# A change to a kernel

A Trainium2 kernel in Tile. Each change is traced through the code before it is run; then its result is given, and at the end why.

## The inputs

From the reference program:

~~~python
D_MODEL = 1024
BATCH = 1
SEQ = 256
DEPTH = 1
CHUNK = 64
Q_BLOCK = 128
N_MEM = 256
MIX_WIDTH = D_MODEL
FOX_WIDTH = MIX_WIDTH // 2
HGRN_WIDTH = MIX_WIDTH - FOX_WIDTH
FOX_HEAD_DIM = 64
FOX_HEADS = FOX_WIDTH // FOX_HEAD_DIM
HGRN_KEY_DIM = 128
HGRN_HEADS = HGRN_WIDTH // HGRN_KEY_DIM
HGRN_VAL_DIM = HGRN_WIDTH // HGRN_HEADS
X_HEADS = 4
X_HEAD_DIM = D_MODEL // X_HEADS
D_FF = 4 * D_MODEL
EPS = 1e-6
SPLITS = (FOX_WIDTH, FOX_WIDTH, FOX_WIDTH, FOX_HEADS, HGRN_WIDTH, HGRN_WIDTH, HGRN_WIDTH, HGRN_WIDTH)
IN_COLS = sum(SPLITS)
MEM_TOKENS = 256
N_MEM_HEADS = 4
DH_MEM = 128
MEM_WIDTH = N_MEM_HEADS * DH_MEM
N_DIFF_HEADS = 8
DH_DIFF = 64
DIFF_Q_WIDTH = N_DIFF_HEADS * 2 * DH_DIFF
DIFF_V_WIDTH = N_DIFF_HEADS * 2 * DH_DIFF
POOL_WINDOWS = (2, 4, 8, 16)
POOL_GROUPS = len(POOL_WINDOWS)
POOL_GROUP_WIDTH = 128
POOL_WIDTH = POOL_GROUPS * POOL_GROUP_WIDTH
N_BRANCHES = 3
D_FF_2 = 2816
CONV_WIDTH = 3
NORM_EPS = 1e-6
_drawn_inputs = setup_inputs
def setup_inputs(seed=0):
    out = dict(first_inputs(seed))
    for name, value in second_inputs(seed + 1).items():
        if name != "x":
            out[name + "_2"] = value
    return out
def setup_inputs(seed=0):
    import zlib
    import numpy as np
    out = dict(_drawn_inputs(seed))
    spreads = {}
    factors = {'norm_mix_g': 2.892,
     'hgrn_lb_logits': 8.0,
     'hgrn_norm_g': 5.323,
     'norm_x_g': 8.0,
     'norm_mem_g': 8.0,
     'lambda_q1_2': 64.0,
     'lambda_k1_2': 3.225,
     'lambda_q2_2': 22.04,
     'norm_mem_2': 8.0,
     'conv_b_2': 3.411,
     'norm_ff_g': 8.0,
     'lambda_k2_2': 8.0,
     'subln_g_2': 8.0,
     'pool_scale_2': 8.0}
    for name, (base, spread) in spreads.items():
        noise = np.random.default_rng([zlib.crc32(name.encode()), seed]).standard_normal(out[name].shape)
        drawn = base * np.exp(spread * noise) if base else spread * noise
        out[name] = __import__('jax').numpy.asarray(drawn.astype(out[name].dtype))
    for name, factor in factors.items():
        out[name] = (out[name] * factor).astype(out[name].dtype)
    return out
~~~

## The kernel

This version passes the check below. Parts that the changes do not touch are left out, as marked.

~~~python
from contextlib import ExitStack
import numpy as np
import concourse.bass as bass
import concourse.tile as tile
from concourse import mybir
from concourse.masks import make_identity
from concourse._compat import with_exitstack
F32 = mybir.dt.float32
F32R = mybir.dt.float32r
BF16 = mybir.dt.bfloat16
U8 = mybir.dt.uint8
AF = mybir.ActivationFunctionType
ALU = mybir.AluOpType
AX = mybir.AxisListType
P = 128
T = 256
D = 1024
EPS = 1e-6
NEG = -1e30
LEVELS = (1, 2, 4, 8, 16, 32)
N_RAW = 3
N_SPLIT = 6
HALVES = (slice(0, 512), slice(512, D))
TILES = (slice(0, P), slice(P, 3 * P))
class Granule:
    def __init__(self, src, nk, ncol, by_col):
        self.src, self.nk, self.ncol, self.by_col = src, nk, ncol, by_col
        self.raw, self.parts = None, [None, None]
@with_exitstack
def two_blocks(ctx: ExitStack, tc: tile.TileContext, a: dict, out: bass.AP):
    nc = tc.nc
    ctx.enter_context(tc.manual_schedule(engines={mybir.EngineType.PE}))
    const = ctx.enter_context(tc.tile_pool(name="const", bufs=1))
    wraw = ctx.enter_context(tc.tile_pool(name="wraw", bufs=N_RAW))
    wspl = ctx.enter_context(tc.tile_pool(name="wspl", bufs=N_SPLIT))
    gpool = ctx.enter_context(tc.tile_pool(name="gpool", bufs=2))
    ppool = ctx.enter_context(tc.tile_pool(name="ppool", bufs=2))
    small = ctx.enter_context(tc.tile_pool(name="small", bufs=16))
    psum = ctx.enter_context(tc.tile_pool(name="psum", bufs=2, space=bass.MemoryType.PSUM))
    V, S, G, PE = nc.vector, nc.scalar, nc.gpsimd, nc.tensor
    uid = [0]
    def nm(base):
        uid[0] += 1
        return f"{base}_{uid[0]}"
    h = const.tile([P, 2, D], F32, name="h")
    xh = const.tile([P, 8, T], F32, name="xh")
    xl = const.tile([P, 8, T], F32, name="xl")
    mh = const.tile([P, 8, T], F32, name="mh")
    ml = const.tile([P, 8, T], F32, name="ml")
    eh = const.tile([P, 8, T], F32, name="eh")
    el = const.tile([P, 8, T], F32, name="el")
    R = [const.tile([P, 2048], F32, name=f"r{i}") for i in range(6)]
    XT, MT, ME = (xh, xl), (mh, ml), (eh, el)
    def mm_t():
        return psum.tile([P, 512], F32, tag="mm", name=nm("mm"))
    def tp_t():
        return psum.tile([P, 512], F32, tag="tp", name=nm("tp"))
    def s_t():
        return psum.tile([P, 512], F32, tag="s", name=nm("s"), bufs=4)
    def sm_t():
        return small.tile([P, 8], F32, tag="sm", name=nm("sm"))
    def p_t():
        return ppool.tile([P, 768], F32, tag="P", name=nm("P"))
    def pt_t():
        return ppool.tile([P, 768], F32, tag="PT", name=nm("PT"))
    def r32(ap):
        return ap.bitcast(F32R)
    def gain(name):
        g = gpool.tile([P, D], F32, tag="g", name=nm("g"))
        ap = a[name]
        row = ap if len(ap.shape) == 2 else ap.rearrange("(o d) -> o d", o=1)
        nc.sync.dma_start(g, row.to_broadcast([P, D]))
        return g
    stream = []
    prog = []
    later = []
    at_dma, at_split, n_used = [0], [0], [0]
    def feed():
        while at_dma[0] < len(stream) and at_split[0] >= 2 * (at_dma[0] - N_RAW + 1):
            g = stream[at_dma[0]]
            g.raw = wraw.tile([P, g.nk, g.ncol], F32, tag="w", name=nm("w"))
            src = g.src.rearrange("(k p) c -> p k c", p=P)
            if at_dma[0]:
                nc.sync.dma_start(g.raw, src)
            else:
                for c in (slice(0, P), slice(P, 2 * P)):
                    nc.sync.dma_start(g.raw[:, :, c], src[:, :, c])
            at_dma[0] += 1
    def split_next(pieces=None, low=V):
        g, i = stream[at_split[0] // 2], at_split[0] % 2
        if g.by_col:
            c = g.ncol // 2
            src, shape = g.raw[:, :, i * c:(i + 1) * c], [P, g.nk, c]
        else:
            k = g.nk // 2
            src, shape = g.raw[:, i * k:(i + 1) * k, :], [P, k, g.ncol]
        hi = wspl.tile(shape, F32R, tag="wh", name=nm("wh"))
        lo = wspl.tile(shape, F32R, tag="wl", name=nm("wl"))
        g.parts[i] = (hi, lo)
        at_split[0] += 1
        if pieces is None:
            S.copy(hi, src)
            low.tensor_tensor(lo, src, hi.bitcast(F32), op=ALU.subtract)
        else:
            k = g.nk // 2
            for p in (np.s_[:, 0:k, :], np.s_[:, k:, :]):
                def piece(p=p):
                    S.copy(hi[p], src[p])
                    G.tensor_tensor(lo[p], src[p], hi[p].bitcast(F32), op=ALU.subtract)
                pieces.append(piece)
        feed()
    def pump(lead=N_SPLIT - 1):
        if at_split[0] < 2 * len(stream) and at_split[0] < n_used[0] + lead:
            split_next()
    def part(g, i, low=V):
        while g.parts[i] is None:
            assert at_split[0] < n_used[0] + N_SPLIT
            split_next(low=low)
        return g.parts[i]
    def release():
        n_used[0] += 1
    def place(fn, gran=None, pieces=()):
        if gran is not None:
            stream.append(gran)
        prog.append((fn, list(pieces)))
    def run(units, at=None):
        at = at or {}
        for i, (fn, gran) in enumerate(units):
            place(fn, gran, at.get(i, ()))
    def do(*pieces):
        prog.append((None, list(pieces)))
    def emit():
        for fn, pieces in prog:
            evac = fn() if fn is not None else None
            todo = later[:]
            later.clear()
            for f in todo:
                f()
            if fn is not None:
                pump()
            if evac is not None:
                evac()
            for f in pieces:
                f()
    def then(*fns):
        def go():
            fns[0]()
            if fns[1:]:
                then(*fns[1:])
        later.append(go)
    def mm3(o, lh, ll, rh, rl, first, last):
        PE.matmul(o, lh, rh, start=first, stop=False)
        PE.matmul(o, lh, rl, start=False, stop=False)
        PE.matmul(o, ll, rh, start=False, stop=last)
    def a_units(src, xt, evac, nk=8):
        g = Granule(src, nk, 2048 // nk, True)
        st = {}
        def block(o, b, w, c):
            for k in range(nk):
                mm3(o[:, b * T:(b + 1) * T], w[0][:, k, c], w[1][:, k, c],
                    r32(xt[0][:, k, :]), r32(xt[1][:, k, :]), k == 0, k == nk - 1)
        def unit(i):
            w = part(g, i)
            if nk == 8:
                if i == 0:
                    st["o"] = mm_t()
                block(st["o"], i, w, slice(0, P))
                release()
                return (lambda: evac(0, st["o"])) if i else None
            else:
                o = mm_t()
                for b in range(2):
                    block(o, b, w, slice(b * P, (b + 1) * P))
                release()
                return lambda: evac(i, o)
        return [(lambda: unit(0), g), (lambda: unit(1), None)]
    def b_part(w, xt, t, k0, o, first, last):
        tok = slice(t * P, (t + 1) * P)
        for k in range(2):
            mm3(o, r32(xt[0][:, k0 + k, tok]), r32(xt[1][:, k0 + k, tok]), w[0][:, k, :], w[1][:, k, :],
                first and k == 0, last and k == 1)
    def b_units(src, xt, evac):
        gs_ = [Granule(src[kq * 512:(kq + 1) * 512, :], 4, 512, False) for kq in range(2)]
        st = {}
        def unit(i):
            if i == 0:
                st["o"] = [mm_t(), mm_t()]
            w = part(gs_[i // 2], i % 2)
            for t in range(2):
                b_part(w, xt, t, 2 * i, st["o"][t], i == 0, i == 3)
            release()
            def ev():
                for t in range(2):
                    evac(t, st["o"][t])
            return ev if i == 3 else None
        return [(lambda i=i: unit(i), gs_[i // 2] if i % 2 == 0 else None) for i in range(4)]
    def cols(w, c0, g):
        return w[:, c0 + g * 256:c0 + (g + 1) * 256]
    def ev_to(dst, scale=None):
        def ev(i, o):
            if scale is None:
                V.tensor_copy(dst, o)
            else:
                S.mul(dst, o, scale)
        return ev
    def grid(w, c0, n, dst, scale=None, xt=XT):
        u = []
        for g in range(n):
            u += a_units(cols(w, c0, g), xt, ev_to(dst[:, g * 512:(g + 1) * 512], scale))
        return u
    def rows(w, c0, n, dst, xt=XT):
        u = []
        for i in range(n):
            u += b_units(w[:, c0 + i * 512:c0 + (i + 1) * 512], xt,
                         lambda t, o, i=i: (V.tensor_copy if t else S.copy)(dst[:, t, i * 512:(i + 1) * 512], o))
        return u
    half = const.tile([P, 1], F32, name="half")
    one = const.tile([P, 1], F32, name="one")
    def power(v, n):
        r = sm_t()
        G.tensor_tensor(r[:, :n], v[:, :n], half.to_broadcast([P, n]), op=ALU.pow)
        return r
    def square(src, acc, eng=S):
        junk = small.tile([P, 512], BF16, tag="junk", name=nm("junk"), bufs=2)
        if eng is S:
            S.activation(junk, src, AF.Square, scale=1.0 / 32, accum_out=acc)
        else:
            V.scalar_tensor_tensor(junk, src, 1.0 / 1024, src, op0=ALU.mult, op1=ALU.mult, accum_out=acc)
    def rstd_row(ss):
        v = sm_t()
        V.tensor_scalar(v[:, 0:1], ss[:, 0:1], ss[:, 1:2], EPS, op0=ALU.add, op1=ALU.add)
        return power(v, 1)
    def scale_row(dst, src, r, g):
        for n in range(2):
            V.scalar_tensor_tensor(dst[:, HALVES[n]], src[:, HALVES[n]], r[:, 0:1], g[:, HALVES[n]],
                                   op0=ALU.mult, op1=ALU.mult)
    def xn_half(t):
        return R[4][:, t * D:(t + 1) * D]
    def split_to(dst, sl, src, scale=None):
        hi, lo = dst
        if scale is None:
            S.copy(r32(hi[sl]), src)
            V.tensor_tensor(r32(lo[sl]), src, hi[sl], op=ALU.subtract)
        else:
            S.activation(r32(hi[sl]), src, AF.Copy, scale=scale)
            V.scalar_tensor_tensor(r32(lo[sl]), src, scale, hi[sl], op0=ALU.mult, op1=ALU.subtract)
    def turn_rows(xn, t, dst, tile=tp_t):
        for c in range(2):
            o = tile()
            for k in range(4):
                kk = 4 * c + k
                PE.transpose(o[:, k * P:(k + 1) * P], xn[:, kk * P:(kk + 1) * P], ident)
            split_to(dst, np.s_[:, 4 * c:4 * c + 4, t * P:(t + 1) * P],
                     o.rearrange("p (k t) -> p k t", k=4))
    def turn_causal(pm):
        o = tp_t()[:, 0:384]
        for i in range(3):
            PE.transpose(o[:, i * P:(i + 1) * P], pm[:, i * P:(i + 1) * P], ident)
        return o
    def causal_exp(s, bias):
        nmx, sums = sm_t(), sm_t()
        pm = p_t().rearrange("p (e c) -> p e c", e=2)
        for e in range(2):
            for i in range(2):
                j = 2 * e + i
                V.tensor_tensor_reduce(pm[:, e, TILES[i]], s[e][:, TILES[i]], bias[:, (1 - i) * P:T], -1.0, 3e38,
                                       ALU.add, ALU.min, nmx[:, j:j + 1])
        for e in range(2):
            for i in range(2):
                j = 2 * e + i
                S.activation(pm[:, e, TILES[i]], pm[:, e, TILES[i]], AF.Exp, bias=nmx[:, j:j + 1], scale=-1.0,
                             accum_out=sums[:, j:j + 1])
        return pm, sums
    def full_softmax(s):
        nmx, sums, rs = sm_t(), sm_t(), sm_t()
        V.tensor_reduce(nmx[:, 0:2], s, axis=AX.X, op=ALU.max, negate=True)
        pm = p_t()[:, 0:512].rearrange("p (t m) -> p t m", t=2)
        for t in range(2):
            S.activation(pm[:, t, :], s[:, t, :], AF.Exp, bias=nmx[:, t:t + 1], accum_out=sums[:, t:t + 1])
        def norm():
            V.reciprocal(rs[:, 0:2], sums[:, 0:2])
            for t in range(2):
                V.tensor_scalar(pm[:, t, :], pm[:, t, :], rs[:, t:t + 1], None, op0=ALU.mult)
        then(norm)
        return pm
    def turn_full(pm):
        o = tp_t()
        for m in range(2):
            for t in range(2):
                PE.transpose(o[:, m * T + t * P:m * T + (t + 1) * P], pm[:, t, m * P:(m + 1) * P], ident)
        pt = pt_t()[:, 0:512]
        S.copy(pt, o)
        return pt.rearrange("p (m t) -> p m t", m=2)
    class Heads:
        def __init__(self, score, turn, pv):
            self.f, self.p, self.t = (score, turn, pv), {}, {}
        def S(self, i):
            def go():
                self.p[i] = self.f[0](i)
            return go
        def T(self, i):
            def go():
                self.t[i] = self.f[1](self.p.pop(i))
            return go
        def V(self, i):
            def go():
                self.f[2](i, self.t.pop(i))
            return go
    class Tail:
        def __init__(self, t, o, g):
            self.t, self.o, self.g, self.ss = t, o, g, sm_t()
            self.h, self.x = h[:, t, :], xn_half(t)
        def half(self, n):
            hn = self.h[:, HALVES[n]]
            V.tensor_tensor(hn, self.o[n], hn, op=ALU.add)
            self.sum_times(hn, n)
        def sum_times(self, src, n):
            square(src, self.ss[:, n:n + 1])
            if n:
                self.r = rstd_row(self.ss)
            self.times(src, n, 0)
        def times(self, src, n, i):
            V.tensor_tensor(self.x[:, HALVES[n]], src, self.g[i][:, HALVES[n]], op=ALU.mult)
        def scale(self, dst, r):
            for n in range(2):
                V.tensor_scalar(dst[:, HALVES[n]], self.x[:, HALVES[n]], r[:, 0:1], None, op0=ALU.mult)
        def renorm(self):
            ss = sm_t()
            for n in range(2):
                square(self.h[:, HALVES[n]], ss[:, n:n + 1])
            r = rstd_row(ss)
            for n in range(2):
                self.times(self.h[:, HALVES[n]], n, 1)
            self.scale(self.x, r)
        def finish(self):
            self.scale(self.x, self.r)
        def turn(self):
            turn_rows(self.x, self.t, XT)
    class BlockEnd(Tail):
        def finish(self):
            self.scale(self.h, self.r)
            self.renorm()
    class PostNorm(Tail):
        def half(self, n):
            self.sum_times(self.o[n], n)
        def scale(self, dst, r):
            V.tensor_scalar(dst[:, HALVES[0]], self.x[:, HALVES[0]], r[:, 0:1], None, op0=ALU.mult)
            S.mul(dst[:, HALVES[1]], self.x[:, HALVES[1]], r[:, 0:1])
        def add(self, c):
            V.scalar_tensor_tensor(self.h[:, c], self.x[:, c], self.r[:, 0:1], self.h[:, c],
                                   op0=ALU.mult, op1=ALU.add)
        def finish(self):
            for n in range(2):
                self.add(HALVES[n])
            self.renorm()
    class Last(PostNorm):
        def finish(self):
            oout = out[0].rearrange("(t p) d -> p t d", p=P)
            for q in range(4):
                c = slice(q * 256, (q + 1) * 256)
                if q < 3:
                    self.add(c)
                else:
                    S.mul(self.x[:, c], self.x[:, c], self.r[:, 0:1])
                    G.tensor_tensor(self.h[:, c], self.x[:, c], self.h[:, c], op=ALU.add)
                nc.sync.dma_start(oout[:, self.t, c], self.h[:, c])
    def end_stage(tails, close, fill, lead=None):
        def first():
            for _ in range(2):
                pump(N_SPLIT)
            close(0)()
            tails()[0].finish()
        def second():
            close(1)()
            tails()[1].finish()
        do(first)
        do(second)
        if lead is not None:
            lead(0, lambda: tails()[1].turn())
            lead(1, None)
        else:
            run(fill, {2 * t: [lambda t=t: tails()[t].turn()] for t in range(2)})
    def out_stage(src, xt, tail, gains, fill=(), at=None, lead=None):
        at = at or {}
        held = (2, 3) if lead is not None else ()
        st = {}
        gr = {(n, kq): Granule(src[kq * 512:(kq + 1) * 512, HALVES[n]], 4, 512, False)
              for n in range(2) for kq in range(2)}
        def unit0(i):
            if i == 0:
                st["o"] = [[s_t(), s_t()] for _ in range(2)]
                st["g"] = gains()
                st["tails"] = [tail(t, st["o"][t], st["g"]) for t in range(2)]
            w = part(gr[0, i // 2], i % 2)
            for t in range(1 if i in held else 2):
                b_part(w, xt, t, 2 * i, st["o"][t][0], i == 0, i == 3)
            if i not in held:
                release()
            if i == 3:
                for t in range(1 if held else 2):
                    st["tails"][t].half(0)
        for i in range(4):
            place(lambda i=i: unit0(i), gr[0, i // 2] if i % 2 == 0 else None, at.get(i, ()))
        stream.extend(gr[1, kq] for kq in range(2))
        def close(t):
            def go():
                for n, j in ([(0, j) for j in held] if t else []) + [(1, j) for j in range(4)]:
                    if held and (t, n, j) == (1, 1, 3):
                        st["tails"][0].turn()
                    b_part(part(gr[n, j // 2], j % 2), xt, t, 2 * j, st["o"][t][n], j == 0, j == 3)
                    if t == 1:
                        release()
                    if t == 1 and n == 0 and j == 3:
                        st["tails"][t].half(0)
                st["tails"][t].half(1)
            return go
        end_stage(lambda: st["tails"], close, fill, lead)
    def ffn(ng, up, w_down, tail, gains, fill=(), hold=2, ahead=2):
        st = {}
        ups = [up(i) for i in range(ng)]
        gr = [Granule(w_down[i * 256:(i + 1) * 256, :], 2, D, False) for i in range(ng)]
        def start():
            st["o"] = [[s_t(), s_t()] for _ in range(2)]
            st["g"] = gains()
            st["tails"] = [tail(t, st["o"][t], st["g"]) for t in range(2)]
        def down(i, k, t, n):
            w, y = part(gr[i], k), ups[i][1]
            tok = slice(t * P, (t + 1) * P)
            mm3(st["o"][t][n], r32(y[0][:, k, tok]), r32(y[1][:, k, tok]),
                w[0][:, 0, HALVES[n]], w[1][:, 0, HALVES[n]], i == 0 and k == 0, i == ng - 1 and k == 1)
        def unit(i, k):
            for t in range(2):
                for n in range(2):
                    down(i, k, t, n)
            release()
        for i in range(-ahead, ng):
            if i == 0:
                do(start)
            if i + ahead < ng:
                run(ups[i + ahead][0])
            if i < 0:
                continue
            if i < ng - hold:
                for k in range(2):
                    place(lambda i=i, k=k: unit(i, k), gr[i] if k == 0 else None)
            else:
                stream.append(gr[i])
        def close(t):
            def go():
                for n in range(2):
                    for i in range(ng - hold, ng):
                        for k in range(2):
                            down(i, k, t, n)
                            if t == 1 and n == 1:
                                release()
                    st["tails"][t].half(n)
            return go
        end_stage(lambda: st["tails"], close, fill)
    ident = const.tile([P, P], F32, name="ident")
    causal = const.tile([P, T], BF16, name="causal")
    dist = const.tile([P, T], F32, name="dist")
    lvl = const.tile([P, 512], U8, name="lvl")
    sel = const.tile([P, 8], F32, name="sel")
    nF = const.tile([P, T], F32, name="nF")
    vt = const.tile([P, 190], F32, name="vt")
    lamv = const.tile([P, 4, 64], F32, name="lamv")
    lam = const.tile([P, 4], F32, name="lam")
    lbc = const.tile([P, 8], F32, name="lbc")
    fbias = const.tile([8, 1], F32, name="fbias")
    cnt = const.tile([P, 4, 16], F32, name="cnt")
    pw = const.tile([P, 4, P], F32, name="pw")
    wfh = const.tile([P, 64], F32, name="wfh")
    wfl = const.tile([P, 64], F32, name="wfl")
    nlam = lam[:, 2:3]
    pool_scale = vt[:, 8:12]
    conv_b = vt[:, 12:56]
    conv_w = (vt[:, 102:146], vt[:, 146:190], vt[:, 56:100])
    hgrn_g = vt[:, 100:101]
    subln_g = vt[:, 101:102]
    w_in = a["w_in"][0]
    def start():
        xin = a["x"][0].rearrange("(t p) d -> p t d", p=P)
        grow = R[5][0:8, 0:P]
        nc.sync.dma_start(grow, a["norm_mix_g"][0].rearrange("(k p) -> k p", p=P))
        for t in range(2):
            nc.sync.dma_start(h[:, t, :], xin[:, t, :])
        feed()
        V.memset(half, -0.5)
        V.memset(one, 1.0)
        make_identity(nc, ident)
        g = const.tile([P, 8], F32, name="g8")
        o = mm_t()[:, 0:P]
        for _ in range(12):
            PE.matmul(o, ident, ident, start=True, stop=True)
        go = mm_t()[:, 0:8]
        PE.transpose(go, grow, ident[0:8, 0:8])
        o = [x.rearrange("p (k t) -> p k t", k=2) for x in (s_t(), s_t(), s_t(), s_t(), tp_t(), tp_t())]
        o = [o[k][:, 0, :] for k in range(6)] + [o[k][:, 1, :] for k in (2, 3)]
        def scale(t, n, r):
            x = xn_half(t)[:, HALVES[n]]
            if n > t:
                S.mul(x, h[:, t, HALVES[n]], r[:, 0:1])
            else:
                V.tensor_scalar(x, h[:, t, HALVES[n]], r[:, 0:1], None, op0=ALU.mult)
        ss = [sm_t(), sm_t()]
        for n in range(2):
            square(h[:, 0, HALVES[n]], ss[0][:, n:n + 1], (S, V)[n])
        r0 = rstd_row(ss[0])
        scale(0, 0, r0)
        for n in range(2):
            square(h[:, 1, HALVES[n]], ss[1][:, n:n + 1], (S, V)[n])
        scale(0, 1, r0)
        r1 = rstd_row(ss[1])
        for n in range(2):
            scale(1, n, r1)
        V.tensor_copy(g, go)
        for t in range(2):
            for k in range(8):
                PE.transpose(o[k][:, t * P:(t + 1) * P], xn_half(t)[:, k * P:(k + 1) * P], ident)
        st1 = ppool.tile([P, 768], F32, tag="P", name="st1")
        st2 = ppool.tile([P, 768], F32, tag="P", name="st2")
        nc.sync.dma_start(st1[0:8, :P], a["hgrn_lb_logits"].rearrange("l (c p) -> (l c) p", p=P))
        nc.sync.dma_start(st1[8:12, :P], a["pool_scale_2"][0].rearrange("(c p) -> c p", p=P))
        nc.sync.dma_start(st1[12:56, :P], a["conv_b_2"][0].rearrange("(c p) -> c p", p=P))
        nc.sync.dma_start(st1[56:100, :P], a["conv_w_2"][0, 2].rearrange("(c p) -> c p", p=P))
        nc.sync.dma_start(st1[100:101, :P], a["hgrn_norm_g"])
        nc.sync.dma_start(st1[101:102, :P], a["subln_g_2"])
        nc.sync.dma_start(st2[0:88, :P], a["conv_w_2"][0, 0:2].rearrange("l (c p) -> (l c) p", p=P))
        lvlf = ppool.tile([P, 768], F32, tag="PT", name="lvlf")
        wf = ppool.tile([P, 768], F32, tag="PT", name="wf")[:, 0:64]
        pieces = []
        for _ in range(2):
            split_next(pieces)
        for p in pieces[0:2]:
            p()
        for k in range(8):
            split_to(XT, np.s_[:, k, :], o[k], g[:, k:k + 1])
            if k in (3, 5):
                pieces[k // 2 + 1]()
        def vectors():
            pv = tp_t()
            PE.transpose(pv[:, 0:102], st1[0:102, :P], ident[0:102, 0:102])
            PE.transpose(pv[:, 102:190], st2[0:88, :P], ident[0:88, 0:88])
            V.tensor_copy(vt, pv[:, 0:190])
            lb, oml, lbt, lbm = sm_t(), sm_t(), sm_t(), sm_t()
            V.tensor_tensor(lbm[:, 0:4], vt[:, 0:4], vt[:, 4:8], op=ALU.max)
            V.tensor_tensor(lbt[:, 0:4], vt[:, 0:4], lbm[:, 0:4], op=ALU.subtract)
            V.tensor_tensor(lbt[:, 4:8], vt[:, 4:8], lbm[:, 0:4], op=ALU.subtract)
            S.activation(lb, lbt, AF.Exp)
            V.tensor_tensor(oml[:, 0:4], lb[:, 0:4], lb[:, 4:8], op=ALU.add)
            V.reciprocal(oml[:, 4:8], oml[:, 0:4])
            V.tensor_tensor(lbc[:, 0:4], lb[:, 0:4], oml[:, 4:8], op=ALU.mult)
            V.tensor_scalar(lbc[:, 4:8], lbc[:, 0:4], -1.0, 1.0, op0=ALU.mult, op1=ALU.add)
        def tables():
            V.tensor_copy(lvl, lvlf[:, 0:512])
            V.tensor_scalar(causal, dist, -1000.0, NEG, op0=ALU.is_lt, op1=ALU.mult)
            V.tensor_copy(r32(wfh), wf)
            V.tensor_tensor(r32(wfl), wf, wfh, op=ALU.subtract)
            V.tensor_tensor(r32(sel), ident[:, 0:8], ident[:, 32:40], op=ALU.add)
            G.memset(nF, 0.0)
            G.memset(attn, 0.0)
        def load_tables():
            nc.sync.dma_start(lvlf[:, 0:512], a["c_lvl"])
            with nc.allow_non_contiguous_dma("eight columns"):
                nc.sync.dma_start(wf.rearrange("p (k c) -> p k c", k=8),
                                  w_in[:, 1536:1544].rearrange("(k p) c -> p k c", p=P))
            nc.sync.dma_start(fbias, a["fox_f_bias"].rearrange("o h -> h o"))
            nc.sync.dma_start(dist, a["c_dist"])
        def load_later():
            for i, n in enumerate(("lambda_q1_2", "lambda_q2_2", "lambda_k1_2", "lambda_k2_2")):
                nc.sync.dma_start(lamv[:, i, :], a[n].to_broadcast([P, 64]))
            nc.sync.dma_start(cnt, a["c_cnt"])
            nc.sync.dma_start(pw, a["pool_w_2"][0].rearrange("g c d -> c g d"))
        def difference():
            V.tensor_tensor(lamv[:, 0:2, :], lamv[:, 0:2, :], lamv[:, 2:4, :], op=ALU.mult)
            V.tensor_reduce(lam[:, 0:2], lamv[:, 0:2, :], axis=AX.X, op=ALU.add)
            S.activation(lam[:, 0:2], lam[:, 0:2], AF.Exp)
            V.tensor_tensor(nlam, lam[:, 1:2], lam[:, 0:1], op=ALU.subtract)
            V.tensor_scalar(nlam, nlam, -0.2, None, op0=ALU.add)
        start.vectors, start.tables, start.difference = vectors, tables, difference
        start.load_tables, start.load_later = load_tables, load_later
    def start_in_order():
        with tc.manual_schedule():
            start()
    do(start_in_order)
    f_, q_ = R[0][:, 0:1024], R[0][:, 1024:2048]
    k_, gs = R[1][:, 0:1024], R[1][:, 1024:2048]
    fq = R[2][:, 0:1024].rearrange("p (j t) -> p j t", j=4)
    fk = R[2][:, 1024:2048].rearrange("p (j t) -> p j t", j=4)
    fv = R[3][:, 0:1024].rearrange("p (t c) -> p t c", t=2)
    gi = R[3][:, 1024:2048].rearrange("p (t c) -> p t c", t=2)
    attn = R[4][:, 0:1024]
    def ev_gf(g):
        def ev(i, o):
            s = slice(g * 512, (g + 1) * 512)
            S.activation(f_[:, s], o, AF.Sigmoid)
            def rest():
                for b in range(2):
                    j = 2 * g + b
                    sj = slice(j * T, (j + 1) * T)
                    V.tensor_scalar(f_[:, sj], f_[:, sj], lbc[:, 4 + j:5 + j], lbc[:, j:j + 1],
                                    op0=ALU.mult, op1=ALU.add)
                G.tensor_scalar(k_[:, s], f_[:, s], -1.0, 1.0, op0=ALU.mult, op1=ALU.add)
            then(rest)
        return ev
    def ev_silu(dst):
        def ev(i, o):
            S.activation(dst, o, AF.Silu)
        return ev
    Tl = {1: f_}
    off = 1024
    for b in (2, 4, 8, 16, 32, 64):
        n = 1024 // b
        Tl[b] = R[4][:, off:off + n]
        off += n
    offd = R[0][:, 0:512]
    def chunks():
        return [(c * 4 + j, slice(j * T + c * P, j * T + (c + 1) * P)) for c in range(2) for j in range(4)]
    def later_blocks(b):
        s = s_t()
        for i, x in chunks():
            q2 = q_[:, x].rearrange("p (n two h) -> p n two h", two=2, h=b)[:, :, 1, :]
            o = s[:, i * 64:(i + 1) * 64].rearrange("p (n h) -> p n h", h=b)
            if b == 64:
                PE.matmul(o[0:64, 0, :], k_[:, x.start:x.start + 64], q2[:, 0, :], start=True, stop=True)
            else:
                PE.matmul(o, k_[:, x], q2, start=True, stop=True)
        return s
    def decay(b):
        n = 512 // b
        f = "p (n two h) -> p n two h"
        tv = Tl[b].rearrange("p (n two) -> p n two", two=2)
        qr = q_.rearrange(f, two=2, h=b)[:, :, 1, :]
        kl = k_.rearrange(f, two=2, h=b)[:, :, 0, :]
        V.tensor_tensor(qr, qr, tv[:, :, 0:1].to_broadcast([P, n, b]), op=ALU.mult)
        V.tensor_tensor(kl, kl, tv[:, :, 1:2].to_broadcast([P, n, b]), op=ALU.mult)
        if b < 64:
            V.tensor_tensor(Tl[2 * b].unsqueeze(2), tv[:, :, 0:1], tv[:, :, 1:2], op=ALU.mult)
    def at_c(c):
        return attn[:, c * 512:(c + 1) * 512]
    def lev_diag():
        s = [s_t(), s_t()]
        for i, x in chunks():
            PE.matmul(s[i // 4][:, i % 4 * P:(i % 4 + 1) * P], k_[:, x], q_[:, x], start=True, stop=True)
        V.tensor_tensor(q_, q_, f_, op=ALU.mult)
        f = "p (g t) -> p g t"
        for c in range(2):
            V.copy_predicated(at_c(c).rearrange(f, g=4), lvl[:, 384:512].unsqueeze(1).to_broadcast([P, 4, P]),
                              s[c].rearrange(f, g=4))
    def lev(i):
        b = LEVELS[i]
        n = 64 // b
        s = later_blocks(b)
        decay(b)
        av = attn.rearrange("p (g n two h) -> p g n two h", g=8, two=2, h=b)[:, :, :, 1, :]
        sv = s.rearrange("p (g n h) -> p g n h", g=8, h=b)
        mask = lvl[:, 64 * i:64 * (i + 1)].rearrange("p (n h) -> p n h", h=b)
        if b == 1:
            V.copy_predicated(av[:, :, :, 0], mask[:, :, 0].unsqueeze(1).to_broadcast([P, 8, n]), sv[:, :, :, 0])
        else:
            V.copy_predicated(av, mask.unsqueeze(1).to_broadcast([P, 8, n, b]), sv)
    def lev64():
        s = later_blocks(64)
        decay(64)
        V.tensor_copy(attn.rearrange("p (g t) -> p g t", g=8)[0:64, :, 64:P],
                      s[0:64, :].rearrange("p (g t) -> p g t", g=8))
    def lev128():
        s = s_t()
        for j in range(4):
            PE.matmul(s[:, j * P:(j + 1) * P], k_[:, j * T:j * T + P], q_[:, j * T + P:(j + 1) * T],
                      start=True, stop=True)
        S.copy(offd, s)
    levels = [lev_diag] + [lambda i=i: lev(i) for i in range(6)] + [lev64, lev128]
    def h_out(c):
        def go():
            o = s_t()
            for j in range(4):
                oj = o[:, j * P:(j + 1) * P]
                js = slice(j * P, (j + 1) * P)
                if c == 1:
                    PE.matmul(oj, offd[:, js], gi[:, 0, js], start=True, stop=False)
                PE.matmul(oj, at_c(c)[:, js], gi[:, c, js], start=(c == 0), stop=True)
            ss, v = sm_t(), sm_t()
            sq = pt_t()[:, 0:512]
            S.activation(sq, o, AF.Square)
            f = "p (j v) -> p j v"
            st = {}
            def sums():
                V.tensor_reduce(ss[:, 0:4], sq.rearrange(f, j=4), axis=AX.X, op=ALU.add)
                V.tensor_scalar(v[:, 0:4], ss[:, 0:4], 1.0 / P, EPS, op0=ALU.mult, op1=ALU.add)
                st["r"] = power(v, 4)
            def scale():
                V.tensor_tensor(at_c(c).rearrange(f, j=4), o.rearrange(f, j=4),
                                st["r"][:, 0:4].unsqueeze(2).to_broadcast([P, 4, P]), op=ALU.mult)
                G.tensor_tensor(at_c(c), at_c(c), gs[:, c * 512:(c + 1) * 512], op=ALU.mult)
            then(sums, scale)
        return go
    def h_turn(c):
        def go():
            o = tp_t()
            for j in range(4):
                PE.transpose(o[:, j * P:(j + 1) * P], at_c(c)[:, j * P:(j + 1) * P], ident)
            split_to(MT, np.s_[:, 4:8, c * P:(c + 1) * P], o.rearrange("p (k t) -> p k t", k=4), hgrn_g)
        return go
    def forget():
        o = tp_t()[0:8, 0:T]
        wh, wl = (r32(x).rearrange("p (k c) -> p k c", k=8) for x in (wfh, wfl))
        for k in range(8):
            mm3(o, wh[:, k, :], wl[:, k, :], r32(xh[:, k, :]), r32(xl[:, k, :]), k == 0, k == 7)
        z = R[3][0:8, 0:768].rearrange("p (i t) -> p i t", i=3)
        V.tensor_scalar(z[:, 0, :], o, fbias, None, op0=ALU.add)
        V.tensor_scalar(z[:, 1, :], z[:, 0, :], -1.0, None, op0=ALU.mult)
        V.tensor_tensor(z[:, 1, :], z[:, 0, :], z[:, 1, :], op=ALU.min)
        V.tensor_scalar(z[:, 0, :], z[:, 0, :], 0.0, None, op0=ALU.min)
        S.activation(z[:, 1, :], z[:, 1, :], AF.Exp)
        S.activation(z[:, 1, :], z[:, 1, :], AF.Ln, bias=one[0:8, :])
        def cum():
            V.tensor_tensor(z[:, 0, :], z[:, 1, :], z[:, 0, :], op=ALU.subtract)
            V.memset(z[:, 1, :], 0.0)
            V.tensor_tensor_scan(z[:, 2, :], z[:, 0, :], z[:, 1, :], 0.0, op0=ALU.add, op1=ALU.add)
            V.tensor_copy(r32(nF[0:8, :]), z[:, 2, :])
            V.tensor_tensor(r32(nF[32:40, :]), z[:, 2, :], nF[0:8, :], op=ALU.subtract)
        then(cum)
    def fox_scores(p):
        s = [s_t(), s_t()]
        for t in range(2):
            tile = TILES[t]
            for e in range(2):
                pr = slice(64 * e, 64 * e + 64)
                PE.matmul(s[e][:, tile], fq[pr, p, t * P:(t + 1) * P], fk[pr, p, 0:(t + 1) * P],
                          start=True, stop=False)
            for e in range(2):
                hd = 2 * p + e
                sh = r32(sel[:, hd:hd + 1]).to_broadcast([P, P])
                PE.matmul(s[e][:, tile], sh, r32(nF[:, 0:(t + 1) * P]), start=False, stop=True)
        pm, sums = causal_exp(s, causal)
        def norm():
            rs = sm_t()
            V.reciprocal(rs[:, 0:4], sums[:, 0:4])
            for e in range(2):
                for i in range(2):
                    eng = V if i else G
                    eng.tensor_scalar(pm[:, e, TILES[i]], pm[:, e, TILES[i]], rs[:, 2 * e + i:2 * e + i + 1], 1.0,
                                      op0=ALU.mult, op1=ALU.mult)
        then(norm)
        return pm
    def fox_turn(pm):
        pt = pt_t().rearrange("p (e c) -> p e c", e=2)
        for e in range(2):
            o = turn_causal(pm[:, e, :])
            if e:
                V.tensor_copy(pt[:, e, :], o)
            else:
                S.copy(pt[:, e, :], o)
        return pt
    def fox_pv(p, pt):
        o = tp_t()[:, 0:T]
        for e in range(2):
            hd = 2 * p + e
            oe = o[64 * e:64 * e + 64, :]
            vs = slice(hd * 64, hd * 64 + 64)
            PE.matmul(oe[:, 0:P], fv[:, 0, vs], pt[:, e, 0:P], start=True, stop=True)
            PE.matmul(oe[:, P:T], fv[:, 0, vs], pt[:, e, P:T], start=True, stop=False)
            PE.matmul(oe[:, P:T], fv[:, 1, vs], pt[:, e, T:3 * P], start=False, stop=True)
        split_to(MT, np.s_[:, p, :], o)
    def mem_rows(name, gname, tmp, tile=tp_t):
        xs = [tmp[:, t * D:(t + 1) * D] for t in range(2)]
        st = {}
        def load():
            src = a[name][0].rearrange("(t p) d -> p t d", p=P)
            st["g"] = gain(gname)
            for t in range(2):
                nc.sync.dma_start(xs[t], src[:, t, :])
        def sums(t):
            def go():
                ss = sm_t()
                for n in range(2):
                    square(xs[t][:, HALVES[n]], ss[:, n:n + 1])
                def mean():
                    st["r"] = rstd_row(ss)
                then(mean, lambda: scale_row(xs[t], xs[t], st["r"], st["g"]))
            return go
# ... lines 783 to 808 left out
    def x_scores(hd):
        s = s_t().rearrange("p (t m) -> p t m", t=2)
        for t in range(2):
            for c in range(2):
                j = 2 * hd + c
                PE.matmul(s[:, t, :], xq[:, j, t * P:(t + 1) * P], xkT[:, j, :], start=(c == 0), stop=(c == 1))
        return full_softmax(s)
    def x_pv(hd, pt):
        o = tp_t()
        for c in range(2):
            cs = slice(hd * 256 + c * P, hd * 256 + (c + 1) * P)
            for m in range(2):
                PE.matmul(o[:, c * T:(c + 1) * T], xv[:, m, cs], pt[:, m, :], start=(m == 0), stop=(m == 1))
        split_to(MT, np.s_[:, 2 * hd:2 * hd + 2, :], o.rearrange("p (c t) -> p c t", c=2))
# ... lines 823 to 835 left out
    def y_tiles(i):
        f = "p (q k t) -> p q k t"
        v = R[i % 4][:, 0:1024].rearrange(f, q=2, k=2)
        y = MT[i // 2 % 2].rearrange("p k t -> p (k t)")[:, i % 2 * 1024:(i % 2 + 1) * 1024].rearrange(f, q=2, k=2)
        return v[:, 0], v[:, 1], y[:, 0], y[:, 1]
    w1 = a["w1"][0]
    def up1(i):
        ra, tt, yh, yl = y_tiles(i)
        def ev(_, o):
            S.activation(ra, o.rearrange("p (k t) -> p k t", k=2), AF.Relu)
            S.activation(r32(yh), ra, AF.Square)
            G.tensor_tensor(tt, ra, ra, op=ALU.mult)
            then(lambda: V.tensor_tensor(r32(yl), tt, yh, op=ALU.subtract))
        return a_units(cols(w1, 0, i), XT, ev), (yh, yl)
    ffn(16, up1, a["w2"][0], BlockEnd, lambda: [gain("final_norm_g"), gain("norm_mix_pre_2")], fill_mv)
    w2i = a["w_in_2"][0]
    QM, UP, GT = 3584, 3072, 4096
# ... lines 853 to 860 left out
    def gates(br):
        u_ = []
        for g in range(4):
            dst = gate[:, g * 512:(g + 1) * 512]
            def ev(i, o, dst=dst):
                S.activation(dst, o, AF.Sigmoid)
            u_ += a_units(cols(w2i, GT + br * D, g), XT, ev)
        return u_
    def m_scores(hd):
        s = s_t().rearrange("p (t m) -> p t m", t=2)
        for t in range(2):
            PE.matmul(s[:, t, :], qm[:, hd, t * P:(t + 1) * P], mk[:, hd, :], start=True, stop=True)
        return full_softmax(s)
    def m_pv(hd, pt):
        o = tp_t()[:, 0:T]
        for m in range(2):
            PE.matmul(o, mv[:, m, hd * P:(hd + 1) * P], pt[:, m, :], start=(m == 0), stop=(m == 1))
        split_to((oh, ol), np.s_[:, hd, :], o)
    def pool_window(g):
        def go():
# ... lines 881 to 884 left out
            while n < w:
                dst = pl[:, g, :] if 2 * n == w else tmp[i % 2]
                G.tensor_copy(dst[:, 0:n], src[:, 0:n])
                G.tensor_tensor(dst[:, n:T], src[:, n:T], src[:, 0:T - n], op=ALU.add)
                src = dst
                i += 1
# ... lines 891 to 896 left out
    def pool_mix(g):
        def go():
            o = tp_t()[:, 0:T]
            PE.matmul(o, pw[:, g, :], pl[:, g, :], start=True, stop=True)
            split_to((ph, pl_), np.s_[:, g, :], o, pool_scale[:, g:g + 1])
        return go
    def ev_branch(c0, first, final=False):
        def ev(i, o):
            s = slice(c0 + i * 512, c0 + (i + 1) * 512)
            if first:
                V.tensor_tensor(mix[:, s], o, gate[:, s], op=ALU.mult)
                return
            V.tensor_tensor(gate[:, s], o, gate[:, s], op=ALU.mult)
            G.tensor_tensor(mix[:, s], mix[:, s], gate[:, s], op=ALU.add)
            if final:
                j = s.start // T
                then(lambda: split_to(XT, np.s_[:, j:j + 2, :], mix[:, s].rearrange("p (k t) -> p k t", k=2)))
        return ev
    def branch(w, xt, first):
        u_ = []
        for c in range(2):
            u_ += a_units(w[:, c * 512:(c + 1) * 512], xt, ev_branch(c * D, first), nk=4)
        return u_
# ... lines 920 to 931 left out
    def d_scores(hd):
        bias = small.tile([P, T], BF16, tag="bias", name=nm("bias"), bufs=2)
# ... lines 934 to 942 left out
        def norm():
            rs = sm_t()
            V.reciprocal(rs[:, 0:4], sums[:, 0:4])
            V.tensor_scalar(rs[:, 2:4], rs[:, 2:4], nlam, None, op0=ALU.mult)
            for i in range(2):
                p1, p0 = pm[:, 1, TILES[i]], pm[:, 0, TILES[i]]
                G.tensor_scalar(p1, p1, rs[:, 2 + i:3 + i], 1.0, op0=ALU.mult, op1=ALU.mult)
            for i in range(2):
                p1, p0 = pm[:, 1, TILES[i]], pm[:, 0, TILES[i]]
                V.scalar_tensor_tensor(p0, p0, rs[:, i:i + 1], p1, op0=ALU.mult, op1=ALU.add)
        then(norm)
        return pm
    def d_turn_p(pm):
        o = turn_causal(pm[:, 0, :])
        pt = pt_t()[:, 0:384]
        S.copy(pt, o)
        return pt
    def d_pv(hd, pt):
        o = tp_t()[:, 0:T]
        hs = slice(hd * P, (hd + 1) * P)
        PE.matmul(o[:, 0:P], pt[:, 0:P], vd[:, 0, hs], start=True, stop=True)
        PE.matmul(o[:, P:T], pt[:, P:T], vd[:, 0, hs], start=True, stop=False)
        PE.matmul(o[:, P:T], pt[:, T:3 * P], vd[:, 1, hs], start=False, stop=True)
        V.tensor_copy(ao[:, :, hs], o.rearrange("p (t v) -> p t v", t=2))
    def d_norm(q4):
        def go():
            hs = slice(q4 * 512, (q4 + 1) * 512)
            ss, v = sm_t(), sm_t()
            f = "p (j v) -> p j v"
            sq = [qd[:, q4 * D + t * 512:q4 * D + (t + 1) * 512] for t in range(2)]
# ... lines 973 to 975 left out
            def sums():
                for t in range(2):
                    V.tensor_reduce(ss[:, 4 * t:4 * t + 4], sq[t].rearrange(f, j=4), axis=AX.X, op=ALU.add)
                V.tensor_scalar(v, ss, 1.0 / P, EPS, op0=ALU.mult, op1=ALU.add)
                st["r"] = power(v, 8)
            def scale():
                r = st["r"]
                V.tensor_scalar(r, r, 0.8, None, op0=ALU.mult)
                for t in range(2):
                    av = ao[:, t, hs].rearrange(f, j=4)
                    V.tensor_tensor(av, av, r[:, 4 * t:4 * t + 4].unsqueeze(2).to_broadcast([P, 4, P]), op=ALU.mult)
            then(sums, scale)
        return go
    def d_turn(q4, t):
        def go():
            o = tp_t()
            for j in range(4):
                c = q4 * 512 + j * P
                PE.transpose(o[:, j * P:(j + 1) * P], ao[:, t, c:c + P], ident)
            split_to(MT, np.s_[:, 4 * q4:4 * q4 + 4, t * P:(t + 1) * P], o.rearrange("p (k t) -> p k t", k=4),
                     subln_g)
        return go
# ... lines 998 to 1021 left out
        def unit():
            for c in range(2):
                g_psum[c][t] = s_t() if c else mm_t()
                n = 2 if c else 4
                for i in range(n):
                    if t == 0 and (c, i) == (1, 1):
                        turn()
                    b_part(part(g_lead[2 * c + i // 2], i % 2, G if (c, i) == (0, 3) else V), XT, t, 2 * i, g_psum[c][t],
                           i == 0, i == 3)
                    if t == 1:
                        release()
            return lambda: S.copy(g_rows[:, 0, t, :], g_psum[0][t])
# ... lines 1034 to 1036 left out
    def lead_rest(i):
        def unit():
            w = part(g_lead[3], i)
            for t in range(2):
                b_part(w, XT, t, 4 + 2 * i, g_psum[1][t], False, i == 1)
            release()
            def evac():
                for t in range(2):
                    S.copy(g_rows[:, 1, t, :], g_psum[1][t])
            return evac if i else None
        return unit
    out_stage(a["w_out_2"][0], XT, PostNorm, lambda: [gain("norm_mix_post_2"), gain("norm_ffn_pre_2")], lead=lead)
    def conv(o, y, j0):
        for b in range(2):
            j = j0 + b
            S.activation(y[:, b, :], o[:, b * T:(b + 1) * T], AF.Identity, scale=conv_w[2][:, j:j + 1],
                         bias=conv_b[:, j:j + 1])
        for b in range(2):
            j = j0 + b
            ob, yb = o[:, b * T:(b + 1) * T], y[:, b, :]
            for lag in (1, 2):
                V.scalar_tensor_tensor(yb[:, lag:T], ob[:, 0:T - lag], conv_w[2 - lag][:, j:j + 1], yb[:, lag:T],
                                       op0=ALU.mult, op1=ALU.add)
    def up2(i):
        yg, yv, yh, yl = y_tiles(i)
        def ev_g(_, o):
            conv(o, yg, 2 * i)
            then(lambda: S.activation(yg, yg, AF.Gelu_apprx_tanh))
        def ev_v(_, o):
            conv(o, yv, 22 + 2 * i)
            G.tensor_tensor(yv, yg, yv, op=ALU.mult)
            def split():
                S.copy(r32(yh), yv)
                V.tensor_tensor(r32(yl), yv, yh, op=ALU.subtract)
            then(lambda: None, split)
        def turn_g():
            o = tp_t()
            for b in range(2):
                for t in range(2):
                    PE.transpose(o[:, b * T + t * P:b * T + (t + 1) * P],
                                 g_rows[:, i // 2, t, (i % 2 * 2 + b) * P:(i % 2 * 2 + b + 1) * P], ident)
            ev_g(0, o)
# ... lines 1079 to 1094 left out
        pair = np.repeat(np.arange(64 // b), b)[None, :]
# ... lines 1096 to 1102 left out
_INS = ['x', 'mem', 'norm_mix_g', 'w_in', 'fox_f_bias', 'hgrn_lb_logits', 'hgrn_norm_g', 'w_out',
# ... lines 1104 to 1108 left out
def kernel(**inputs):
# ... lines 1110 to 1118 left out
    for name, value in values.items():
        v = _np.ascontiguousarray(value)
        arrays[f"in_{name}_dram"] = v
        args[name] = nc.dram_tensor(
            f"in_{name}_dram", v.shape, _mybir.dt.from_np(v.dtype), kind="ExternalInput").ap()
    out = nc.dram_tensor("out_0_dram", (1, T, D), F32, kind="ExternalOutput").ap()
# ... lines 1125 to 1129 left out
~~~

## The check

Each version is built for the chip and then run in the instruction-level simulator with its race detector on. The run must end, and the outputs must be finite and agree with the reference within bounds. A version can fail by a data race, a semaphore race, a deadlock, NaN or inf, wrong values, a read of memory that it has not written, or a refusal by the build. The simulator fills memory that was never written with NaN and refuses most reads of bytes that still belong to an earlier tile. Tile gives a tile its slot at its first write; tiles of one tag take their slots in the order in which the code first writes them, while other ready work may be reordered; a deadlock over slots is found when the kernel is built.

## Change 1, to the kernel above

~~~diff
--- before.py
+++ after.py
@@ -227,9 +227,10 @@
         else:
             V.scalar_tensor_tensor(junk, src, 1.0 / 1024, src, op0=ALU.mult, op1=ALU.mult, accum_out=acc)
     def rstd_row(ss):
-        v = sm_t()
-        V.tensor_scalar(v[:, 0:1], ss[:, 0:1], ss[:, 1:2], EPS, op0=ALU.add, op1=ALU.add)
-        return power(v, 1)
+        r = sm_t()
+        G.tensor_scalar(r[:, 1:2], ss[:, 0:1], EPS, 1.0, op0=ALU.add, op1=ALU.mult)
+        G.tensor_scalar(r[:, 0:1], ss[:, 1:2], r[:, 1:2], -0.5, op0=ALU.add, op1=ALU.pow)
+        return r
     def scale_row(dst, src, r, g):
         for n in range(2):
             V.scalar_tensor_tensor(dst[:, HALVES[n]], src[:, HALVES[n]], r[:, 0:1], g[:, HALVES[n]],
~~~

### Trace

1. The diff has one hunk, in `rstd_row`. The temporary `v` and its `V.tensor_scalar` go, and so does the call to `power(v, 1)`. One `sm` tile `r` of [128, 8] F32 replaces two. GpSimd writes column 1 from `ss` column 0, then column 0 from `ss` column 1 with column 1 of `r` as pointer scalar. No PSUM bank, no explicit semaphore and no DMA is touched.

2. Are the values the same? Before, v = ss0 + ss1 + 1e-6 was raised to `half`, which `V.memset(half, -0.5)` sets. Now r1 = (ss0 + 1e-6) * 1.0, and r0 = (ss1 + r1) ^ -0.5. With ss0 = 0.6 and ss1 = 0.4, both give 1.000001 ^ -0.5. Only the order of the fp32 additions differs. The squares are scaled by 1/32 before squaring or by 1/1024 on one factor of the product, so the two halves sum to a mean over 1024 columns, as before.

3. Can the base be zero or negative? Each half is a sum of squares, so at least 0, and EPS is added before the power. The base is at least 1e-6 and the result at most 1000. No NaN or inf comes from this.

4. Who writes each byte read? `ss[:, 0:1]` and `ss[:, 1:2]` come from the `accum_out` of `square(..., ss[:, n:n + 1])` for n = 0 and 1. In `Tail.sum_times`, `rstd_row` runs only under `if n:`, after both. In `start`, both squares of a row precede its call, on ScalarE for n = 0 and VectorE for n = 1. `renorm` and `mean` in `mem_rows` also follow both squares. `r[:, 1:2]` is written by the first added line before the second reads it. Columns 2 to 7 are never written.

5. Does any caller read another column of the result? `scale_row`, `Tail.scale`, `PostNorm.add`, `Last.finish` and the local `scale` in `start` all take `[:, 0:1]`. Column 1, now holding ss0 + EPS, is read by none of them. The four and eight column users, `h_out` and `d_norm`, call `power` directly, which is unchanged. That closes the shape question.

6. Is the GpSimd pair ordered? The second instruction reads what the one just before it on that queue wrote. The Trainium skill's GPSIMD Engine Reference warns that consecutive Pool instructions are no barrier between cores when one reads partitions another core wrote. Here partition p reads only partition p, so core k reads its own 16 partitions. The read is also a declared operand, so the framework's access history sees the dependency and can place its wait. The instruction writes column 0 and reads column 1, so there is no overlap within it.

7. Are the cross-engine edges kept? The removed VectorE instruction carried waits on the ScalarE accumulator. GpSimd now reads `ss` itself, so those edges attach to its two instructions. The readers of column 0 on VectorE and ScalarE waited on a GpSimd write before and still do. All are tracked tiles in SBUF, with no hand-written wait.

8. Can slots run out? Tag `sm` has 16 slots. One call took two, `v` and `r`; it now takes one, first written by the first added line after `ss`. In `start` the order is ss0, r0, ss1, r1, so four tiles are first written instead of six. The manually ordered stretch therefore asks for fewer slots. In `BlockEnd.finish`, `self.r` and the renorm pair for each of two tails likewise need fewer. The change adds no wait of an old tile on a newer one.

9. Are the operands legal? GpSimd touches only SBUF here, since `ss` and `r` come from `small`. All are F32 [128, 1]. A pointer first scalar with an immediate second one already appears on GpSimd in `fox_scores.norm`, `rs[...], 1.0`; two immediates appear in `ev_gf`. `ALU.pow` runs on GpSimd in `power`, but as `tensor_tensor`. Could `pow` as `op1` of `tensor_scalar` be refused there? The Trainium skill does not say, and no printed line shows that form. It remains the open point, with no evidence of a refusal.

10. Does the position in `start` matter? Under `tc.manual_schedule()`, both additions sit on GpSimd after the squares of that row and before `scale`. The squares of a row need `h`, `junk` and `ss`, none of which depends on that row's result, so no cycle forms.

11. The riskiest new access is the pointer read of `r[:, 1:2]` right after its write; same-partition ownership and the tracked operand close it. The residual doubt is the `pow` form in step 9. The forecast is a pass.

Verdict before the run: it passes the check (chance of passing: 86 in 100).

### Result

The version was refused by the build.

~~~text
AssertionError: tensor_scalar on nc.gpsimd: op0=add and op1=pow must each be one of bypass, add, subtract, mult, max, min, is_equal, is_gt, is_ge, is_le, is_lt, the Pool engine's TENSOR_SCALAR op set (neuron-cc: NCC_IXCG966 "Instruction engine check failed (Pool)"; a bit-vector op pair is a Vector-engine-only form there, NCC_IBIR766). not_equal and the bit-vector ops run on nc.vector.tensor_scalar; divide, pow, mod and abs_max on neither engine's tensor_scalar
  line 144, in emit: f()
  line 585, in start_in_order: start()
  line 509, in start: r0 = rstd_row(ss[0])
  line 232, in rstd_row: G.tensor_scalar(r[:, 0:1], ss[:, 1:2], r[:, 1:2], -0.5, op0=ALU.add, op1=ALU.pow)
~~~

## Trying a fix

Step 9 found this: the second added line gives `nc.gpsimd` `tensor_scalar` `op1=ALU.pow`, which the Pool set excludes; VectorE's `tensor_scalar` lacks it too. The sum must use listed operations, with the power a GpSimd `tensor_tensor` against `half`, as in `power`.

~~~diff
--- before.py
+++ after.py
@@ -230,5 +230,6 @@
         r = sm_t()
         G.tensor_scalar(r[:, 1:2], ss[:, 0:1], EPS, 1.0, op0=ALU.add, op1=ALU.mult)
-        G.tensor_scalar(r[:, 0:1], ss[:, 1:2], r[:, 1:2], -0.5, op0=ALU.add, op1=ALU.pow)
+        G.tensor_scalar(r[:, 2:3], ss[:, 1:2], r[:, 1:2], 1.0, op0=ALU.add, op1=ALU.mult)
+        G.tensor_tensor(r[:, 0:1], r[:, 2:3], half.to_broadcast([P, 1]), op=ALU.pow)
         return r
     def scale_row(dst, src, r, g):
~~~

Both `tensor_scalar` lines now use only add and mult, and the power takes the form that `power` already builds with n = 1. `half` is set to -0.5 before the first call. The result stays (ss0 + EPS + ss1) ^ -0.5. The new column 2 lies inside the same `sm` tile, so no slot is added. One more tracked GpSimd dependency on the same partitions is the only new risk, and it is small. A pass is expected. Chance of passing: 93 in 100.

The patched version passed the check.

The run confirms that the build accepts this form and the slots, and that the values and races pass in the simulator; it was not run on a chip. The patch cures the fault and keeps the change's aim: one `sm` tile, written by GpSimd alone. It gives up the two-instruction form, since three GpSimd instructions now stand there. The other printed `pow`, in `power`, already uses `tensor_tensor` and needs no mending.

## Why change 1 failed

The rule comes from the build's message: an operator is accepted per engine and per instruction, and `tensor_scalar` takes `pow` on neither GpSimd nor VectorE. Before the change the lines were protected by their split: `V.tensor_scalar` did only the two adds, and `power` raised the sum through a `G.tensor_tensor` against `half`.

On a chip. The build refuses this version, so no program exists and nothing reaches a chip.

The trace in hindsight. Step 9 named the right doubt but weighed it wrongly: with "no evidence of a refusal", the lack of a rule counted as permission. The precedents it named, `fox_scores.norm` and `ev_gf`, use only `mult` and `add`; they support the first added `tensor_scalar` and the operand form of the second, but not its `pow`.

The printed code gave a sign. `power` spends a constant tile, `half`, filled with -0.5 and broadcast as a tensor, on a `tensor_tensor` with `pow`. That does not prove a refusal, but it marks the pair of operator and instruction as the deciding risk. Step 11 instead ranked the pointer read of `r[:, 1:2]` as the riskiest access, left `pow` as a residual doubt and forecast a pass.

The patched version keeps that pointer read and passes, which bears out steps 6 and 7 for this check. Step 8's count of `sm` tiles in `start`, four instead of six, holds there too.

To carry over. When a change moves an ALU operator to another instruction or another engine, check that operator against that instruction's op set on that engine; `pow` built as a GpSimd `tensor_tensor` is no evidence for `tensor_scalar`.
